# A change to a kernel

A Trainium2 kernel in raw Bass. Each change is traced through the code before it is run; then its result is given, and at the end why.

## The inputs

From the reference program:

~~~python
D_MODEL = 1024
BATCH = 1
SEQ = 2048
DEPTH = 1
DEC_BATCH = 8
DEC_SEQ = 4
PAST_LEN = 2048
PAGE_SIZE = 128
C_CONV = 512
CONV_W = 31
N_HEADS = 8
N_KV_HEADS = 4
HEAD_DIM = 64
Q_PER_KV = N_HEADS // N_KV_HEADS
ATTN_W = N_HEADS * HEAD_DIM
N_IDX_HEADS = 8
IDX_DIM = 64
TOPK_MAX = 256
Q_BLOCK = 128
N_GROUPS = 4
EXP_PER_GROUP = 8
N_EXPERTS = N_GROUPS * EXP_PER_GROUP
EXPERT_TOP_K = 2
D_EXPERT = 256
MOE_BLOCK = 128
DN_ALPHA = (2 * DEPTH) ** 0.25
DN_BETA = (8 * DEPTH) ** -0.25
LN_EPS = 1e-5
SPLIT_SIZES = (C_CONV, C_CONV, N_HEADS * HEAD_DIM, N_KV_HEADS * HEAD_DIM, N_KV_HEADS * HEAD_DIM,
               N_IDX_HEADS * IDX_DIM, IDX_DIM, N_IDX_HEADS, 2 * D_MODEL)
N_IN = sum(SPLIT_SIZES)
SPLIT_POINTS = tuple(np.cumsum(SPLIT_SIZES)[:-1].tolist())
kernel_name = 'hybrid_conformer_dsa_hmoe_step'
~~~

The reference program's inputs, by name, type and shape:

~~~text
x_prompt: float32 [1, 2048, 1024]
x_sample: float32 [8, 4, 1024]
cache_k: float32 [1, 160, 128, 4, 64]
cache_v: float32 [1, 160, 128, 4, 64]
cache_kidx: float32 [1, 160, 128, 64]
state_conv: float32 [1, 8, 30, 512]
page_table: int32 [8, 16]
w_in: float32 [1, 1024, 4680]
b_in: float32 [1, 4680]
conv_w: float32 [1, 31, 512]
conv_b: float32 [1, 512]
conv_ln_g: float32 [1, 512]
conv_ln_b: float32 [1, 512]
w_conv_out: float32 [1, 512, 1024]
w_attn_out: float32 [1, 512, 1024]
w_out: float32 [1, 1024, 1024]
ln1_g: float32 [1, 1024]
ln1_b: float32 [1, 1024]
router_group_w: float32 [1, 1024, 4]
router_group_b: float32 [1, 4]
router_expert_w: float32 [1, 1024, 32]
router_expert_b: float32 [1, 32]
w_gate: float32 [1, 32, 1024, 256]
w_up: float32 [1, 32, 1024, 256]
w_down: float32 [1, 32, 256, 1024]
ln2_g: float32 [1, 1024]
ln2_b: float32 [1, 1024]
~~~

## The kernel

This version passes the check below. Parts that the changes do not touch are left out, as marked.

~~~python
from contextlib import ExitStack
import concourse.bass as bass
from concourse import mybir
F32 = mybir.dt.float32
I32 = mybir.dt.int32
ALU = mybir.AluOpType
ACT = mybir.ActivationFunctionType
AX = mybir.AxisListType
P = 128
D = 1024
KD = D // P
T = 2048
DB, DS = 8, 4
S = DB * DS
TT = T + S
NT = T // P
# ... lines 17 to 20 left out
NH, NKV, HD = 8, 4, 64
NIH = 8
TOPK = 256
# ... lines 24 to 30 left out
class Chain:
    def __init__(self, eng, sem):
        self.eng, self.sem, self.count = eng, sem, 0
    def link(self, ins):
        self.count += 1
        ins.then_inc(self.sem, 1)
        self.eng.wait_ge(self.sem, self.count)
    def mark(self, ins):
        self.count += 1
        ins.then_inc(self.sem, 1)
# ... lines 41 to 58 left out
    def sb(self, name, shape, dt=F32):
        return self.ctx.enter_context(self.nc.sbuf_tensor(self.tag + name, shape, dt))
    def ps(self, name, shape, dt=F32):
        return self.ctx.enter_context(self.nc.psum_tensor(self.tag + "ps_" + name, shape, dt))
    def sem(self, name):
        self.sems.append(self.nc.alloc_semaphore(self.tag + name))
        return self.sems[-1]
# ... lines 66 to 100 left out
BLOCKS = list(column_blocks())
# ... lines 102 to 109 left out
EARLY_TILES = [2, 3, 4, 5, 6, 7]
# ... lines 111 to 116 left out
    at = 0
# ... lines 118 to 137 left out
def front(nc, c, arena, early, edges, kT, kiT, v_tok, wi_tok):
    early_round_at = dict(early_rounds())
    with Phase(nc, "p_") as ph:
# ... lines 141 to 180 left out
        both = ph.ps("kvw", [P, 2, 512])
# ... lines 182 to 216 left out
        with ph.block() as block:
            @block.sync
            def _(sp):
                w_in = c.inp["w_in"][0].rearrange("(k p) n -> p k n", p=P)
                def weights(n):
                    _, _, slot, _, col, rows, _ = BLOCKS[n]
# ... lines 223 to 286 left out
            def _(pool):
# ... lines 288 to 308 left out
                for n, half, slot, blk, col, rows, kind in BLOCKS:
# ... lines 310 to 315 left out
                    nc.gpsimd.tensor_tensor(w_lo[:, slot], w[:, slot], w_hi[:, slot].bitcast(F32), ALU.subtract).then_inc(w_split[slot], 1)
# ... lines 317 to 335 left out
                    if n == ROWS_AT + 2:
                        pool.wait_ge(u_kept, 2)
                        pool.dma_start(out["conv_prompt"][0, 0], utok[0:HIST]).then_inc(u_stored, 16)
                        for b in range(DB):
                            pool.dma_start(out["conv_sample"][0, b, HIST - DS:HIST], utok[S + b * DS:S + b * DS + DS]).then_inc(u_stored, 16)
# ... lines 341 to 350 left out
            def _(pe):
# ... lines 352 to 370 left out
                def product(n, tb, ks):
                    _, half, slot, _, _, rows, _ = BLOCKS[n]
# ... lines 373 to 406 left out
                def keep(t):
# ... lines 408 to 415 left out
                    nc.tensor.transpose(kw[0:n, 0:KI_ROWS], sti[:, t % 2, 0:n], c.ident[0:KI_ROWS, 0:KI_ROWS]).then_inc(t_turned, 1)
# ... lines 417 to 449 left out
                def early_dots(i):
# ... lines 451 to 456 left out
                    for x in range(2):
                        rows = slice(x * HD, x * HD + HD)
                        nc.tensor.matmul(both[:, x, 0:b - a], e_qi[rows, m, (t - 2) * P:(t - 1) * P], kiT[rows, a:b], start=True, stop=True).then_inc(e_full, 1)
# ... lines 460 to 509 left out
            def _(act):
# ... lines 511 to 517 left out
                def evict(n, tb):
                    _, half, slot, blk, _, rows, kind = BLOCKS[n]
# ... lines 520 to 529 left out
                    nc.scalar.activation(into[0:rows, tb * width:(tb + 1) * width], acc[slot][tb][0:rows, 0:width], func,
                                         bias=c.cols[0:rows, blk:blk + 1]).then_inc(acc_kept, 1)
                def store(n):
                    _, half, slot, _, col, rows, _ = BLOCKS[n]
                    first, tokens, _ = HALVES[half]
                    act.wait_ge(acc_kept, chunks_before(n + 1))
                    act.dma_start(c.featT[col:col + rows, first:first + tokens], stage[0:rows, slot, 0:tokens]).then_inc(stored[slot], 16)
# ... lines 537 to 558 left out
                def early_relu(i):
# ... lines 560 to 563 left out
                    nc.scalar.activation(e_relu[i % 2][:, :, 0:b - a], both[:, :, 0:b - a], ACT.Relu, scale=float(HD) ** -0.5).then_inc(e_kept, 1)
                def early_count(p):
# ... lines 566 to 570 left out
                    for k, t in enumerate(EARLY_GROUPS[g]):
# ... lines 572 to 574 left out
                        nc.scalar.activation((e_sure, e_edge)[(p + k) % 2][:, 0:(t + 1) * P], early_row(early, t), ACT.Sign, bias=e_mid[:, r, i:i + 1], scale=-1.0,
                                             accum_out=e_count[:, r, i:i + 1]).then_inc(e_counted, 1)
# ... lines 577 to 599 left out
                for n, half, slot, blk, col, rows, kind in BLOCKS:
                    for tb in range(HALVES[half][2]):
# ... lines 602 to 619 left out
                        if n == EARLY_AT and tb == 0:
                            act.wait_ge(e_turned, 1)
                            nc.scalar.activation(wi_tok[:, 2:8, :], kw[:, 0:6 * NIH].rearrange("p (t h) -> p t h", t=6), ACT.Identity,
                                                 scale=float(NIH) ** -0.5).then_inc(e_weighed, 1)
# ... lines 624 to 637 left out
            def _(dve):
                ch = Chain(dve, s_chain)
                def turn(half, j):
                    i, n = 2 * (8 * half + j), rows_in(half, j)
                    for h in range(2):
                        dve.wait_ge(x_hi_done, i + h + 1)
                        at = slice(j * P, j * P + n)
                        nc.vector.tensor_tensor(x_lo[:, 4 * h:4 * h + 4, at], turn_bank[(i + h) % 4].rearrange("p (k t) -> p k t", k=4)[:, :, 0:n],
                                                x_hi[:, 4 * h:4 * h + 4, at].bitcast(F32), ALU.subtract).then_inc(x_kept, 1)
# ... lines 647 to 669 left out
                def convolve(half, b):
# ... lines 671 to 685 left out
                    dve.sem_inc(conv_done, 1)
# ... lines 687 to 775 left out
                for half in range(2):
# ... lines 777 to 784 left out
                    if half:
# ... lines 786 to 790 left out
                        nc.vector.tensor_copy(utok[S:2 * S], kw[S:2 * S, :]).then_inc(u_kept, 1)
# ... lines 792 to 829 left out
BIG = 1e30
# ... lines 831 to 834 left out
    def __init__(self, ph, n, rows=P):
        self.low, self.width, self.mid, self.count, self.step, self.high, self.top, self.need = (
            ph.sb(f"th_{x}", [rows, n]) for x in ("low", "width", "mid", "count", "step", "high", "top", "need"))
# ... lines 838 to 849 left out
def search_end(ch, eng, th):
    ch.link(eng.tensor_scalar(th.width[:], th.width[:], 8.0, None, ALU.mult))
    ch.link(eng.tensor_tensor(th.high[:], th.low[:], th.width[:], ALU.add))
def select_row_tile(ch, nc, score, low, high, need, sure, edge, run):
    ch.link(nc.vector.tensor_scalar(sure, score, high, None, ALU.is_gt, ALU.add, accum_out=need))
# ... lines 855 to 870 left out
    for t, first, each in ((7, 0, 1), (4, 5, 2), (5, 10, 2), (2, 24, 1), (3, 30, 2)):
# ... lines 872 to 891 left out
    first, last = PACE[t] * part // 4, PACE[t] * (part + 1) // 4
# ... lines 893 to 895 left out
    at = sum(PACE[:t]) + first + places.index(i)
    return at % PIECES, at // PIECES
def dotted_in(g):
    for q, first in enumerate(DOTS_FROM):
# ... lines 900 to 969 left out
def attend_prompt(nc, c, early, edges, kT, kiT, v_tok, wi_tok):
    at = Counts()
    with Phase(nc, "q_") as ph:
# ... lines 973 to 975 left out
        sc_mem = ph.sb("sc", [P, 2, T])
        sc = [sc_mem[:, i] for i in range(2)] + [c.late[:, i * T:(i + 1) * T] for i in range(2)]
        relu = c.shared[:, 0:4096].rearrange("p (a x n) -> p a x n", a=2, x=2)
        junk_act = ph.sb("junk_act", [P, T], mybir.dt.bfloat16)
        sure, edge = ph.sb("sure", [P, T], mybir.dt.bfloat16), ph.sb("edge", [P, T], mybir.dt.bfloat16)
# ... lines 981 to 992 left out
        step = ph.sb("step", [P, 2])
        passed, under, over = ph.sb("passed", [P, HALVINGS]), ph.sb("under", [P, 2, HALVINGS + 1]), ph.sb("over", [P, 2, HALVINGS + 1])
        low, high, need = (ph.sb(n, [P, NT]) for n in ("low", "high", "need"))
# ... lines 996 to 1006 left out
        made, relu_used, range_ready, bound_ready, o_kept, chosen, mask_ready = (
            ph.sem(n) for n in ("made", "relu_used", "range_ready", "bound_ready", "o_kept", "chosen", "mask_ready"))
# ... lines 1009 to 1025 left out
        with ph.block() as block:
# ... lines 1027 to 1053 left out
            def _(pe):
                def dots(j, m, chunks):
                    if m == 0:
                        pe.wait_ge(qi_loaded[j % 2], 16 * (j // 2 + 1))
                    for k, (a, b) in list(enumerate(cuts(seek_length(j), 512)))[chunks]:
# ... lines 1059 to 1061 left out
                        for x in range(2):
                            rows = slice(x * HD, x * HD + HD)
                            nc.tensor.matmul(ps_s[k % 2][:, 512 * x:512 * x + b - a], qi_st[rows, j % 2, m, :], kiT[rows, a:b],
                                             start=True, stop=True).then_inc(s_full[k % 2], 1)
                def scores(g, u):
# ... lines 1067 to 1074 left out
                    for k0, k1 in cuts(b - a, 512):
                        for x in range(2):
                            rows = slice(x * HD, x * HD + HD)
# ... lines 1078 to 1153 left out
            def _(act):
# ... lines 1155 to 1181 left out
                def exp(g, x):
# ... lines 1183 to 1188 left out
                    nc.scalar.activation(row, row, ACT.Exp, bias=negmax[:, g % 2, x:x + 1], scale=SM_SCALE,
                                         accum_out=total[:, t % 2, g % 4, x:x + 1]).then_inc(exp_done, 1)
                def count_y(g, i):
# ... lines 1192 to 1196 left out
                    nc.scalar.activation(junk_act[:, 0:n], sc_row(j)[:, 0:n], ACT.Sign, bias=mid[:, j % 4, r:r + 1], scale=-1.0,
                                         accum_out=count[:, j % 4, r:r + 1]).then_inc(counted[1], 1)
# ... lines 1199 to 1247 left out
            def _(dve):
# ... lines 1249 to 1267 left out
                def bracket(j):
# ... lines 1269 to 1272 left out
                    nc.vector.tensor_reduce(most[:, j:j + 1], row[:, 0:n - TOPK + 1], AX.X, ALU.max).then_inc(range_ready, 1)
                def count_x(j, r):
                    n = seek_length(j)
                    dve.wait_ge(mid_ready[0], j // 2 * HALVINGS + r + 1)
                    nc.vector.tensor_scalar(junk_dve[:, 0:n], sc_row(j)[:, 0:n], mid[:, j % 4, r:r + 1], None, ALU.is_ge, ALU.add,
                                            accum_out=count[:, j % 4, r:r + 1]).then_inc(counted[0], 1)
                def choose(j, stage):
                    n = seek_length(j)
                    score, s, e = sc_row(j)[:, 0:n], sure[:, 0:n], edge[:, 0:n]
                    if stage == 0:
                        if j:
                            dve.wait_ge(mask_ready, j)
                        dve.wait_ge(bound_ready, j + 1)
                        ch.mark(nc.vector.tensor_reduce(low[:, j:j + 1], under[:, j % 2], AX.X, ALU.max))
                        ch.link(nc.vector.tensor_reduce(high[:, j:j + 1], over[:, j % 2], AX.X, ALU.min))
                        ch.link(nc.vector.tensor_scalar(s, score, high[:, j:j + 1], None, ALU.is_le, ALU.add, accum_out=need[:, j:j + 1]))
                    elif stage == 1:
                        ch.mark(nc.vector.tensor_scalar(need[:, j:j + 1], need[:, j:j + 1], float(TOPK - n), None, ALU.add))
                        ch.link(nc.vector.tensor_scalar(e, score, low[:, j:j + 1], None, ALU.is_lt))
                    elif stage == 2:
                        ch.link(nc.vector.tensor_tensor_scan(score, s, e, 0.0, ALU.add, ALU.subtract))
                    else:
                        nc.vector.scalar_tensor_tensor(e, score, need[:, j:j + 1], e, ALU.is_gt, ALU.max).then_inc(chosen, 1)
# ... lines 1296 to 1305 left out
                def masked(g, u, heads=(0, 1)):
# ... lines 1307 to 1310 left out
                    if g % 4 == 0 and u == 0 and TILES[t] in SEEK:
                        dve.wait_ge(mask_ready, SEEK.index(TILES[t]) + 1)
# ... lines 1313 to 1386 left out
            def _(pool):
# ... lines 1388 to 1393 left out
                def narrow(j, r):
# ... lines 1395 to 1398 left out
                    nc.gpsimd.tensor_scalar(mid[:, j % 4, r + 1:r + 2], mid[:, j % 4, r:r + 1], step[:, j % 2:j % 2 + 1], width[:, j % 4, r + 1:r + 2],
                                            ALU.add, ALU.subtract).then_inc(mid_ready[j % 2], 1)
                def bounds(j):
# ... lines 1402 to 1411 left out
                    pool.sem_inc(bound_ready, 1)
                def finish(j):
# ... lines 1414 to 1416 left out
                    nc.gpsimd.tensor_scalar(sc_row(j)[:, 0:n], sure[:, 0:n], -HUGE, 0.0, ALU.mult, ALU.add).then_inc(mask_ready, 1)
# ... lines 1418 to 1451 left out
    at = [c.late[:, i * D:(i + 1) * D] for i in (0, 1, 2, 3, 4, 6, 7)]
# ... lines 1453 to 1459 left out
        at = c.late[:, 5 * D:6 * D]
# ... lines 1461 to 1464 left out
def load_sample_queries(sp, c):
    q = SampleQueries(c)
    for x in range(2):
        half = slice(x * HD, (x + 1) * HD)
# ... lines 1469 to 1475 left out
    sp.dma_start(q.kTn, c.featT[COL_K:COL_V, T:TT].rearrange("(g p) t -> p g t", p=P)).then_inc(c.new_loaded, 16)
def index_rows_of(c, bp):
    return c.shared[:, 2048 * bp:2048 * bp + 2048].rearrange("p (x n) -> p x n", x=2)
# ... lines 1479 to 1484 stand in the diff
HB = P // 2
NHB = (2 * TT - NE) // HB + NE
NBLK = (NHB + 1) // 2
NCUT = (TT + HB - 1) // HB
KR = 14
EARLY_ROUNDS = 12
# ... lines 1491 to 1497 stand in the diff
PV_AT = (MIX_SLOTS + 17, MIX_SLOTS + 35)
NORM_AT = (MIX_SLOTS + 25, MIX_SLOTS + 43)
OT_AT = (MIX_SLOTS + 26, MIX_SLOTS + 44)
# ... lines 1501 to 1503 left out
class Sample:
    def __init__(self, ph):
        self.sc = ph.sb("sc", [S, LS])
        self.selT = ph.sb("selT", [S, 2, P])
        self.own_kv = ph.sb("own_kv", [P, NKV])
        self.th = ThresholdMemory(ph, 1, S)
def rounds_at(pos):
    if pos is None or pos >= MIX_SLOTS:
        return []
    doubled = 2 * MIX_SLOTS - MIX_ROUNDS
    return [pos] if pos < doubled else [2 * pos - doubled, 2 * pos - doubled + 1]
class FirstInputs:
    def __init__(self, ph):
# ... lines 1517 to 1523 left out
        self.wide = ph.sb("wide", [P, 2 * LS])
# ... lines 1525 to 1527 left out
NR = 4
def first_rows(first):
    return first.wide[:, 0:NR * D].rearrange("p (k n) -> p k n", k=NR)
def prepare(nc, c, mem, y_s, room, branch_weights, first):
    with Phase(nc, "n_") as ph:
        samples = SampleQueries(c)
        kin, qraw, kTn, wcol = samples.kin, samples.raw, samples.kTn, samples.wcol
        sm = ph.sb("sm", [P, 2, LS])
        qis = ph.sb("qis", [P, DB, NIH, DS])
        qbd = ph.sb("qbd", [P, DB, 2, NH, DS])
        dots = ph.sb("dots", [P, 2, LS])
        wsel = ph.sb("wsel", [P, 2, S])
# ... lines 1540 to 1571 left out
        with ph.block() as block:
            @block.sync
            def _(sp):
# ... lines 1575 to 1577 left out
                for g in range(2):
# ... lines 1579 to 1581 left out
                    if g == 0:
                        sp.dma_start(first_rows(first), c.inp["w_out"][0].rearrange("(k p) n -> p k n", p=P)[:, 0:NR]).then_inc(first.wo_loaded, 16)
# ... lines 1584 to 1591 left out
            def _(pool):
# ... lines 1593 to 1608 left out
                nc.gpsimd.affine_select(out=own, in_=own, compare_op=ALU.is_ge, fill=0.0, base=0, pattern=[[-32, 4], [-8, NKV]], channel_multiplier=1).then_inc(own_made, 1)
                pool.wait_ge(own_made, 1)
                nc.gpsimd.affine_select(out=own, in_=own, compare_op=ALU.is_ge, fill=0.0, base=7, pattern=[[32, 4], [8, NKV]], channel_multiplier=-1).then_inc(own_made, 1)
# ... lines 1612 to 1720 left out
            def _(act):
# ... lines 1722 to 1729 left out
                def relu_new():
                    act.wait_ge(dots_full, 40)
                    nc.scalar.activation(dots[:, :, 2048:LS], pD[0][:, 0:2 * DS].rearrange("p (g n) -> p g n", g=2), ACT.Relu, scale=IDX_SCALE).then_inc(dots_kept, 1)
# ... lines 1733 to 1743 left out
                def count(r):
                    act.wait_ge(mid_ready, r + 1)
                    nc.scalar.activation(junk, mem.sc[:], ACT.Sign, bias=mem.th.mid[:], scale=-1.0, accum_out=mem.th.count[:]).then_inc(counted, 1)
# ... lines 1747 to 1763 left out
            def _(dve):
# ... lines 1765 to 1772 left out
                def queries():
# ... lines 1774 to 1780 left out
                    dve.sem_inc(q_ready, 1)
# ... lines 1782 to 1788 left out
                def weights():
                    dve.wait_ge(sel_turned, 1)
                    dve.wait_ge(w_loaded, 128)
                    for g in range(2):
                        nc.vector.tensor_scalar(wsel[:, g, :], pD[1][:, g * S:(g + 1) * S], wcol[:, g:g + 1], float(NIH) ** -0.5, ALU.mult, ALU.mult).then_inc(sel_ready, 1)
# ... lines 1794 to 1806 left out
                def keep_new(g):
                    dve.wait_ge(n_full, 4 * g + 4)
                    nc.vector.tensor_copy(sm[:, g, 2048:LS], pss[:, 0:DS]).then_inc(n_kept, 1)
                def keep_sums():
# ... lines 1811 to 1814 left out
                    nc.vector.tensor_copy(mem.sc[:, 2048:LS], pD[0][0:S, 0:DS]).then_inc(sum_kept[0], 1)
                def bounds():
# ... lines 1817 to 1822 left out
                    dve.sem_inc(mid_ready, 1)
                def narrow(r):
                    dve.wait_ge(counted, r + 1)
                    search_round(ch, nc.vector, mem.th, [(0, 1, SIGNS_LEFT, ALU.is_le)])
                    dve.sem_inc(mid_ready, 1)
# ... lines 1828 to 1845 left out
                for u in range(6, 32):
                    keep(u)
                    if u == 7:
                        bounds()
                    if scored_after(u) is not None:
# ... lines 1851 to 1857 left out
def mix(nc, c, mem, y_s, room, wc, wa, branch_weights, first, logits, pk):
    NB = T // 512
    items = [ORDER[4 * b:4 * b + 4] if b < LAST_BLOCK else ORDER[4 * b:] for b in range(NB)]
    with Phase(nc, "x2_") as ph:
        wo = room
        sm = ph.sb("sm", [P, LS])
        gain, bias = ph.sb("gain", [P, D]), ph.sb("bias", [P, D])
        rb = ph.sb("rb", [P, NL])
        wo_hi, wo_lo = (ph.sb(n, [P, NR, D], F32R) for n in ("wo_hi", "wo_lo"))
        mT_hi, mT_lo = (ph.sb(n, [P, NR, 512], F32R) for n in ("mT_hi", "mT_lo"))
        ms_hi, ms_lo = (ph.sb(n, [P, NR, S], F32R) for n in ("ms_hi", "ms_lo"))
        wr = first.wr
        oT, o_loaded, g_loaded = first.oT, first.o_loaded, first.g_loaded
        oT_s = ph.sb("oT_s", [P, CB, S])
# ... lines 1872 to 1877 left out
        mT = c.shared[:, 2 * D:2 * D + (KD - NR) * 512].rearrange("p (k t) -> p k t", k=KD - NR)
# ... lines 1879 to 1882 left out
        gs = sm[:, 0:512].rearrange("p (f t) -> p f t", t=S)
        gates_s, prod_s = sm[:, 512:1024], sm[:, 1024:1536]
        mT_s = sm[:, 1536:1792].rearrange("p (k t) -> p k t", t=S)
        work = ph.sb("work", [P, (SLOTS + 1) * P])
# ... lines 1887 to 1898 stand in the diff
        pC = ph.ps("C", [P, 2, 512])
        pX, pS = ph.ps("X", [P, 512]), ph.ps("S", [P, 512])
        o_weights, affine, made, x_loaded = (ph.sem(n) for n in ("o_weights", "affine", "made", "x_loaded"))
# ... lines 1902 to 1905 left out
        sm_loaded, mask_ready, mask_full, mask_used, max_ready, exp_done, p_turned, p_kept, v_used, vnew_loaded, pv_done, so_ready, so_turned, so_kept = (
            ph.sem(n) for n in ("sm_loaded", "mask_ready", "mask_full", "mask_used", "max_ready", "exp_done", "p_turned", "p_kept", "v_used", "vnew_loaded",
                                "pv_done", "so_ready", "so_turned", "so_kept"))
        gs_loaded, gs_turned, gs_kept, sb_full, prod_done, st_full, ms_done = (
# ... lines 1910 to 1915 stand in the diff
        def turned_into(n, h):
            return pB[1] if h and n % 4 != 3 and n < NT else pX
        def mask_bank(g, i):
            return pS if g == 0 else pX if i < 2 else pB[0]
        def step_of(start, n, pos):
            for g in range(2):
                if pos is not None and start[g] <= pos < start[g] + n[g]:
# ... lines 1923 to 1926 left out
        with ph.block() as block:
            @block.sync
            def _(sp):
# ... lines 1930 to 1955 left out
                for b in range(NB):
                    for f in range(2, KD):
                        if f + GS - 2 < KD:
                            gate(b, f + GS - 2)
                        if b and f == 3:
# ... lines 1961 to 1966 stand in the diff
                    if b == 0:
                        sp.dma_start(sm[:], c.s_raw[0]).then_inc(sm_loaded, 16)
                    if b < LAST_BLOCK:
# ... lines 1970 to 1976 left out
                        sp.dma_start(gs, c.featT[COL_G:N_IN, T:TT].rearrange("(f p) t -> p f t", p=P)).then_inc(gs_loaded, 16)
                    for m, t in enumerate(items[b]):
                        residual(n)
# ... lines 1980 to 1985 stand in the diff
                        n += 1
                store(n - 1)
                sp.wait_ge(x1_stored[0], 16 * (NT // 2 + 1))
                sp.wait_ge(x1_stored[1], 16 * (NT // 2))
            @block.gpsimd
            def _(pool):
                v_rows = c.inp["cache_v"][0].rearrange("n (a s) h d -> (n a) (s h d)", s=2)
                def values(k):
                    g, i = k // 8, k % 8
# ... lines 1995 to 2001 stand in the diff
                def new_values(g):
                    if g:
                        pool.wait_ge(pv_done, 4)
# ... lines 2005 to 2016 left out
                def split(b, f):
                    pool.wait_ge(m_hi_done, NR * b + f + 1)
                    nc.gpsimd.tensor_tensor(mT_lo[:, f], raw[:, f % 2], mT_hi[:, f].bitcast(F32), ALU.subtract).then_inc(m_split, 1)
# ... lines 2020 to 2024 left out
                for b in range(NB):
                    for f in range(KD):
                        if f < NR:
                            split(b, f)
                        if b == 0 and f == NR:
                            pool.wait_ge(first.s_stored[1], 16)
                            pool.dma_start(rb[:, 0:NG], c.inp["router_group_b"].to_broadcast([P, NG])).then_inc(affine, 16)
# ... lines 2032 to 2037 stand in the diff
                        sample(place_of(b, m, 0))
                        pool.wait_ge(var_ready, n + 1)
                        nc.gpsimd.tensor_tensor(mv[0:r, 1:2], mv[0:r, 1:2], eps[0:r], ALU.pow).then_inc(rstd_ready, 1)
                        sample(place_of(b, m, 1))
                        n += 1
            @block.tensor
            def _(pe):
# ... lines 2045 to 2056 stand in the diff
                        if g:
                            pe.wait_ge(so_kept, 2)
                        pe.wait_ge(mask_used, 5 + 5 * g)
                    else:
                        pe.wait_ge(p_kept, 5 * g + t)
                    if t == 4:
                        m = nc.tensor.transpose(pS[0:DS, 0:P], sm[:, 2048:LS], c.ident[:])
                    else:
                        p = sm[:, 0:2048].rearrange("r (p s) -> r s p", s=SLOTS)
                        for s in range(4):
                            m = nc.tensor.transpose(pS[:, s * P:(s + 1) * P], p[:, 4 * t + s, :], c.ident[:])
                    m.then_inc(p_turned, 1)
                def values(g, i):
# ... lines 2070 to 2073 left out
                    for s in range(2):
                        for b in range(4):
                            m = nc.tensor.matmul(pS[32 * b:32 * b + 32, 0:2 * P], pT[:, 2 * i + s, 32 * b:32 * b + 32], vv[:, k % 2, b, s * 2 * P:(s + 1) * 2 * P],
# ... lines 2077 to 2079 left out
                    if i == 7:
                        pe.wait_ge(vnew_loaded, 16 * (g + 1))
                        for b in range(4):
                            nc.tensor.matmul(pS[32 * b:32 * b + 32, 0:2 * P], pT[0:DS, SLOTS, 32 * b:32 * b + 32], vnew[:, b, :], start=False, stop=True).then_inc(pv_done, 1)
                def turn_sample(g):
                    pe.wait_ge(so_ready, g + 1)
                    for x in range(2):
                        nc.tensor.matmul(pS[x * HD:(x + 1) * HD, 0:P], so[:], c.ident[:], start=True, stop=True).then_inc(so_turned, 1)
                def turn_gates():
                    pe.wait_ge(gs_loaded, 16)
                    for j in range(4):
                        for q in range(4):
                            m = nc.tensor.matmul(pB[0][32 * q:32 * q + 32, j * P:(j + 1) * P], gs[:, 4 * q + j, :], c.ident[:], start=True, stop=True)
# ... lines 2093 to 2105 left out
                def turn_products():
                    pe.wait_ge(prod_done, 1)
                    for q in range(4):
                        if q:
                            pe.wait_ge(st_full, q)
                        for j in range(4):
                            rows = slice(32 * q, 32 * q + 32)
                            at = 256 * (q // 2) + 32 * (4 * (q % 2) + j)
                            m = nc.tensor.matmul(pB[0][:, at:at + S], prod_s[rows, j * P:(j + 1) * P], c.ident[rows, rows], start=True, stop=True)
# ... lines 2115 to 2120 stand in the diff
                        turn_probs(*step_of(TURN_AT, (5, 5), pos))
                    if step_of(PV_AT, (8, 8), pos):
                        values(*step_of(PV_AT, (8, 8), pos))
# ... lines 2124 to 2142 left out
                def out(n, h):
# ... lines 2144 to 2149 left out
                    at, half = slice(s * P, s * P + r), slice(h * 512, (h + 1) * 512)
                    for k in range(NR):
# ... lines 2152 to 2155 left out
                    for k in range(NR, KD):
                        x = mT[:, k - NR, at] if t < NT else mT_s[:, k, :]
                        m = nc.tensor.matmul(sums_of(n)[0:r, h, :], x, wo[:, k - NR, half], start=False, stop=(k == KD - 1))
                    if h:
                        m.then_inc(c_full, 1)
                def turn(n, h):
# ... lines 2162 to 2168 left out
                    else:
                        pe.wait_ge(x_kept, 2 * n + (1 if turned_into(n, 1) is pX else 0))
# ... lines 2171 to 2183 left out
                for b in range(NB):
# ... lines 2185 to 2196 left out
                    pe.wait_ge(m_split, NR * b + NR)
                    if b == 0:
                        pe.wait_ge(o_weights, 16)
                        pe.wait_ge(wo_split, NR)
# ... lines 2201 to 2216 left out
            def _(act):
                def sample(pos):
                    for r in rounds_at(pos):
                        if r:
                            act.wait_ge(mid_ready, r)
                        nc.scalar.activation(sure, mem.sc[:], ACT.Sign, bias=mem.th.mid[:], scale=-1.0, accum_out=mem.th.count[:]).then_inc(counted, 1)
                    if step_of(EXP_AT, (1, 1), pos):
                        g = step_of(EXP_AT, (1, 1), pos)[0]
                        act.wait_ge(max_ready, g + 1)
                        nc.scalar.activation(sm[:], sm[:], ACT.Exp, bias=negmax[:, g:g + 1], scale=SM_SCALE, accum_out=total[:, g:g + 1]).then_inc(exp_done, 1)
                    if step_of(TURN_AT, (5, 5), pos):
# ... lines 2228 to 2231 left out
                        if t == 4:
                            nc.scalar.copy(pT[0:DS, SLOTS, :], pS[0:DS, 0:P]).then_inc(p_kept, 1)
                        else:
                            nc.scalar.copy(pT[:, 4 * t:4 * t + 4, :], pS[:].rearrange("p (s r) -> p s r", s=4)).then_inc(p_kept, 1)
                    if step_of(OT_AT, (1, 1), pos):
                        g = step_of(OT_AT, (1, 1), pos)[0]
                        act.wait_ge(so_turned, 2 * g + 2)
                        for x in range(2):
                            half = slice(x * HD, (x + 1) * HD)
                            src = pS[half, 0:P].rearrange("d (b k x q) -> d x k b q", b=4, k=CB, x=2)[:, x]
# ... lines 2242 to 2259 left out
                for b in range(NB):
                    for f in range(KD):
# ... lines 2262 to 2265 left out
                        if b == 0 and f == 0:
                            for k in range(NR):
                                round_weights(k)
                        sample(16 * b + f)
                        if f < NR:
# ... lines 2271 to 2279 left out
                keep(n - 1, 1)
            @block.vector
            def _(dve):
# ... lines 2283 to 2304 stand in the diff
                        dve.wait_ge(sm_loaded, 16 * (g + 1))
                    dve.wait_ge(mask_full, 5 * g + i + 1)
                    first = -3e38 if i == 0 else top[:, g, i - 1:i]
                    ch.link(nc.vector.tensor_tensor_reduce(sm[:, k0:k0 + w], mask_bank(g, i)[:, 0:w], sm[:, k0:k0 + w], 1.0, first, ALU.add, ALU.max, top[:, g, i:i + 1]))
                    dve.sem_inc(mask_used, 1)
                    if i == 4:
                        nc.vector.tensor_scalar(negmax[:, g:g + 1], top[:, g, i:i + 1], -SM_SCALE, None, ALU.mult).then_inc(max_ready, 1)
                def normalise(g):
# ... lines 2313 to 2318 left out
                    ch.link(nc.vector.tensor_scalar(so[:], pS[:, 0:HD], part[:, 0:1], None, ALU.mult))
                    for kv in range(1, NKV):
                        ch.link(nc.vector.scalar_tensor_tensor(so[:], pS[:, kv * HD:(kv + 1) * HD], part[:, kv:kv + 1], so[:], ALU.mult, ALU.add))
                    dve.sem_inc(so_ready, 1)
                def sample(pos):
                    for r in rounds_at(pos):
# ... lines 2325 to 2332 stand in the diff
                        normalise(step_of(NORM_AT, (1, 1), pos)[0])
                    if pos == SBRANCH_AT:
                        dve.wait_ge(gs_kept, 1)
                        dve.wait_ge(sb_full, 4)
                        nc.vector.tensor_tensor(prod_s, pB[0], gates_s, ALU.mult).then_inc(prod_done, 1)
                def split_weights(k):
                    dve.wait_ge(wo_hi_done, k + 1)
                    nc.vector.tensor_tensor(wo_lo[:, k], wo_raw[:, k], wo_hi[:, k].bitcast(F32), ALU.subtract).then_inc(wo_split, 1)
                for k in range(NR):
# ... lines 2342 to 2348 left out
                for b in range(NB):
                    for f in range(KD):
                        i = 8 * b + f
                        dve.wait_ge(g_loaded[i % GS], 48 * (i // GS + 1))
                        ch.mark(nc.vector.tensor_tensor(t1[:], conv_b[i % GS], gates[i % GS][:, 0, :], ALU.mult))
# ... lines 2354 to 2356 left out
                        if f < NR and NR * b + f >= 2:
                            dve.wait_ge(m_split, NR * b + f - 1)
                        dst = raw[:, f % 2] if f < NR else mT[:, f - NR, :]
# ... lines 2360 to 2371 left out
                    for m, t in enumerate(items[b]):
# ... lines 2373 to 2387 left out
                        dve.sem_inc(c_kept, 1)
# ... lines 2389 to 2394 left out
                        if STURN_AT == place_of(b, m, 1):
# ... lines 2396 to 2400 left out
                            nc.vector.tensor_tensor(ms_lo[:], mT_s[:, 0:NR], ms_hi[:].bitcast(F32), ALU.subtract).then_inc(ms_done, 1)
# ... lines 2402 to 2407 left out
                        dve.sem_inc(x1_ready, 1)
# ... lines 2409 to 2459 left out
        self.rows = ph.sb("rows", [P, 2, D])
# ... lines 2461 to 2471 left out
def gather_rows(pool, c, w, slot_tok, j):
    pool.indirect_dma_start(w.rows[:, j % 2, :], None, c.x1, bass.IndirectOffsetOnAxis(ap=slot_tok[:, j:j + 1], axis=0)).then_inc(w.x_loaded[j % 2], 16)
# ... lines 2474 to 2490 left out
def route(nc, c, logits, pk, gate, place, slot_tok, tables, last, w):
    expert_of, weight_slot, is_new = tables
    BF16 = mybir.dt.bfloat16
    with Phase(nc, "r_") as ph:
        wk = PickWork(ph, 1)
        both = ph.sb("both", [P, NTL, NE], BF16)
# ... lines 2497 to 2522 left out
        with ph.block() as block:
# ... lines 2524 to 2531 left out
            def _(pool):
# ... lines 2533 to 2538 left out
                nc.gpsimd.affine_select(out=square, in_=square, compare_op=ALU.is_gt, fill=0.0, base=0, pattern=[[1, P]], channel_multiplier=-1).then_inc(below_made, 1)
# ... lines 2540 to 2553 left out
            def _(pe):
# ... lines 2555 to 2567 left out
                nc.tensor.matmul(pe_row[0:1, 0:NHB], exc[:], c.ident[0:NHB, 0:NHB], start=True, stop=True).then_inc(row_full, 1)
# ... lines 2569 to 2576 left out
            def _(dve):
# ... lines 2578 to 2583 left out
                dve.sem_inc(m_ready, 1)
                ch.link(nc.vector.tensor_tensor(ratio[:], pk.tops[:, 1], pk.tops[:, 0], ALU.subtract))
                dve.sem_inc(e_ready, 1)
# ... lines 2587 to 2597 left out
                nc.vector.tensor_scalar(exc[:], exc[:], float(NE - 1), None, ALU.min).then_inc(exc_ready, 1)
# ... lines 2599 to 2609 left out
                dve.sem_inc(tables_ready, 1)
# ... lines 2611 to 2624 left out
                for a in range(2):
                    for t0, t1 in parts:
# ... lines 2627 to 2630 left out
                        dve.sem_inc(places_ready, 1)
# ... lines 2632 to 2638 left out
                nc.vector.tensor_scalar(slot_tok[:], pslot[:, 0:NBLK], float(MIDDLE), None, ALU.add).then_inc(slots_known, 1)
def experts(nc, c, slot_tok, tables, place, last, w):
    weight_slot = tables[1]
    with Phase(nc, "e_") as ph:
# ... lines 2643 to 2655 left out
        x_turned, x_kept, gu_full, sg_done, h_done, h_turned, h_kept, y_full, seen, gub_used, gub_kept, db_kept, seen_sp, seen_dve = (
            ph.sem(n) for n in ("x_turned", "x_kept", "gu_full", "sg_done", "h_done", "h_turned", "h_kept", "y_full", "seen", "gub_used", "gub_kept",
                                "db_kept", "seen_sp", "seen_dve"))
# ... lines 2659 to 2661 left out
        with ph.block() as block:
            @block.sync
            def _(sp):
                def gate_up(j, a):
                    sp.wait_ge(gu_full, 2 * j + 2)
                    sp.sem_inc(seen_sp, 1)
                    for x in range(2):
                        load_gate_up(sp, c, w, tables, 2 * j + x, a + x)
                def down(j, a):
                    sp.wait_ge(y_full, 4 * j - 4)
                    sp.sem_inc(seen_sp, 1)
# ... lines 2673 to 2686 left out
                for j in range(NBLK - 4, NBLK):
# ... lines 2688 to 2692 left out
                    if j == NBLK - 4:
                        sp.wait_ge(x_turned, 2 * NBLK + 4)
                        sp.dma_start(w.rows[:, 0, :], c.inp["ln2_g"].to_broadcast([P, D])).then_inc(w.affine_loaded, 16)
                        sp.dma_start(w.rows[:, 1, :], c.inp["ln2_b"].to_broadcast([P, D])).then_inc(w.affine_loaded, 16)
# ... lines 2697 to 2715 left out
            def _(pe):
                pe.sem_inc(x_turned, 4)
                pe.sem_inc(gu_full, 4)
# ... lines 2719 to 2725 left out
                def up(slot, j, s, turn):
# ... lines 2727 to 2730 left out
                    pe.sem_inc(seen, 1)
# ... lines 2732 to 2749 left out
                def down(slot, j, s, turn):
# ... lines 2751 to 2754 left out
                    for h in range(2):
                        pe.wait_ge(y_kept[h], j + 1)
                        pe.sem_inc(seen, 1)
# ... lines 2758 to 2782 left out
            def _(act):
                act.sem_inc(x_kept, 2)
                act.sem_inc(y_kept[1], 1)
# ... lines 2786 to 2813 left out
            def _(dve):
                dve.sem_inc(h_done, 2)
                dve.sem_inc(y_kept[0], 1)
# ... lines 2817 to 2865 left out
def combine(nc, c, gate, place, last, w):
    rows = [min(P, TT - t * P) for t in range(NTL)]
    H = D // 2
    with Phase(nc, "o_") as ph:
# ... lines 2870 to 2879 left out
        with ph.block() as block:
# ... lines 2881 to 2900 left out
            def _(act):
                def diagonal(t):
# ... lines 2903 to 2905 left out
                    for a in range(2):
                        nc.scalar.activation(diag[0:n, t % ZS, a, :], c.ident[0:n, :], ACT.Identity, scale=gate[0:n, a, t:t + 1]).then_inc(diag_made, 1)
                def square(t):
# ... lines 2909 to 2912 left out
                    nc.scalar.activation(squares[0:n, :], z(t)[0:n, :], ACT.Square, bias=mean[0:n, t:t + 1], accum_out=var[0:n, t:t + 1]).then_inc(var_ready, 1)
# ... lines 2914 to 2944 left out
            def _(dve):
                def sum_up(t):
# ... lines 2947 to 2950 left out
                    nc.vector.scalar_tensor_tensor(z(t)[0:n, :], z(t)[0:n, :], ALPHA, pZ[t % ZS][0:n].rearrange("p h d -> p (h d)"), ALU.mult, ALU.add,
                                                   accum_out=total[0:n, t:t + 1]).then_inc(summed, 1)
# ... lines 2953 to 2981 left out
def build(nc, inp, out, upto=99, skip=()):
# ... lines 2983 to 2993 left out
    with Phase(nc, "g_") as g:
# ... lines 2995 to 3001 left out
        c.ident = g.sb("ident", [P, P])
# ... lines 3003 to 3005 left out
        with Phase(nc, "a_") as ph:
# ... lines 3007 to 3010 left out
            edges = ph.sb("edges", [P, 2, len(EARLY_TILES)])
# ... lines 3012 to 3061 left out
~~~

## The check

Each version is built for the chip and then run in the instruction-level simulator with its race detector on. The run must end, and the outputs must be finite and agree with the reference within bounds. A version can fail by a data race, a semaphore race, a deadlock, NaN or inf, wrong values, a read of memory that it has not written, or a refusal by the build. The simulator fills memory that was never written with NaN and refuses most reads of bytes that still belong to an earlier tile. The race detector takes semaphore waits and drains, with what follows from them, as order. Queue order serves between TensorE's matmuls and transposes, except in the row-tile case below; on another engine it does not order a compute instruction's write after an earlier compute instruction's read, whatever the distance. It also counts as data races, when nothing orders them, two engines on one PSUM bank and 32-partition quadrant, reads included; two matmuls from different row tiles of one tiling mode into one bank and quadrant; and two Pool instructions in which different Q7 cores both read or both write the same 16 partitions, the cores being counted from each operand's start partition. A wait on an engine's compute instruction covers its earlier compute instructions. Most reads of SBUF or PSUM bytes last written under another tensor's name are refused, padding included.

## Change 1, to the kernel above

~~~diff
--- before.py
+++ after.py
@@ -1479,6 +1479,7 @@
 LS = 2048 + DS
 CHUNKS = [(i * 512, 512) for i in range(4)] + [(2048, DS)]
 SLOTS = 16
+LQ = LS // 4
 NG, NE, EPG, F = 4, 32, 8, 256
 NL = NG + NE
 NTL = NT + 1
@@ -1491,7 +1492,7 @@
 FIRST_ROUND = 8
 MIX_ROUNDS = ROUNDS - EARLY_ROUNDS
 MIX_SLOTS = 14
-SELECT_AT = MIX_SLOTS
+ENDS_AT, TALLY_AT, CHOOSE_AT = MIX_SLOTS - 1, MIX_SLOTS, MIX_SLOTS + 1
 MASK_AT = (MIX_SLOTS + 6, MIX_SLOTS + 24)
 EXP_AT = (MIX_SLOTS + 11, MIX_SLOTS + 29)
 TURN_AT = (MIX_SLOTS + 12, MIX_SLOTS + 30)
@@ -1887,12 +1888,14 @@
         vv = first.wide[:, 0:4096].rearrange("p (a b n) -> p a b n", a=2, b=4)
         pT = work[:].rearrange("p (s r) -> p s r", s=SLOTS + 1)
         sure = work[0:S, 0:LS]
-        edge, run = (first.wide[0:S, i * LS:(i + 1) * LS] for i in range(2))
+        part_sc, part_sure, part_edge, part_run = (first.wide[:, i * LQ:(i + 1) * LQ] for i in range(4))
+        same_row, later_part = (first.wide[:, 4 * LQ + i * P:4 * LQ + (i + 1) * P] for i in range(2))
+        edges, part_edges = ph.sb("edges", [S, 2]), ph.sb("part_edges", [P, 2])
+        part_count, part_need = ph.sb("part_count", [P, 1]), ph.sb("part_need", [P, 1])
         wo_raw = first_rows(first)
         vnew = ph.sb("vnew", [DS, 4, 2 * P])
         wk = PickWork(ph, 4)
         so = c.shared[:, 4096:4096 + HD]
-        bounds = ph.sb("bounds", [S, 1])
         top, negmax, total, part = ph.sb("top", [P, 2, len(CHUNKS)]), ph.sb("negmax", [P, 2]), ph.sb("total", [P, 2]), ph.sb("part", [P, NKV])
         AB = ph.ps("AB", [P, 4, 512])
         pB = [AB[:, 2 + i, :] for i in range(2)]
@@ -1910,6 +1913,8 @@
             ph.sem(n) for n in ("gs_loaded", "gs_turned", "gs_kept", "sb_full", "prod_done", "st_full", "ms_done"))
         v_loaded = [ph.sem(f"v_loaded{i}") for i in range(2)]
         mid_ready, counted = ph.sem("mid_ready"), ph.sem("counted")
+        parts_loaded, edges_ready, edges_loaded, tables_made, tallied, tally_full, parts_masked = (
+            ph.sem(n) for n in ("parts_loaded", "edges_ready", "edges_loaded", "tables_made", "tallied", "tally_full", "parts_masked"))
         wo_hi_done, wo_split, m_hi_done, m_split = (ph.sem(n) for n in ("wo_hi_done", "wo_split", "m_hi_done", "m_split"))
         def sums_of(n):
             return pC if n % 2 else AB[:, 0:2, :]
@@ -1961,6 +1966,9 @@
                             store(n - 1)
                         if b == 0 and f == 3:
                             sp.dma_start(wo[:], w_out[:, NR:KD]).then_inc(o_weights, 16)
+                            sp.wait_ge(wo_split, NR)
+                            for q in range(4):
+                                sp.dma_start(part_sc[q * S:(q + 1) * S, :], mem.sc[:, q * LQ:(q + 1) * LQ]).then_inc(parts_loaded, 16)
                         if 16 * b + f > TURN_AT[0] + 4 >= 16 * b + f - 1:
                             sp.wait_ge(p_turned, 5)
                             sp.dma_start(sm[:], c.s_raw[1]).then_inc(sm_loaded, 16)
@@ -1980,6 +1988,14 @@
                         if m:
                             store(n - 1)
                         for pos in (16 * b + 8 + 2 * m, 16 * b + 9 + 2 * m):
+                            if pos == ENDS_AT:
+                                sp.wait_ge(edges_ready, 1)
+                                for q in range(4):
+                                    sp.dma_start(part_edges[q * S:(q + 1) * S, :], edges[:]).then_inc(edges_loaded, 16)
+                            if pos == CHOOSE_AT:
+                                sp.wait_ge(parts_masked, 1)
+                                for q in range(4):
+                                    sp.dma_start(mem.sc[:, q * LQ:(q + 1) * LQ], part_sc[q * S:(q + 1) * S, :]).then_inc(mask_ready, 16)
                             if pos - 1 == TURN_AT[0] + 4:
                                 sp.wait_ge(p_turned, 5)
                                 sp.dma_start(sm[:], c.s_raw[1]).then_inc(sm_loaded, 16)
@@ -1995,7 +2011,7 @@
                     if k >= 2:
                         pool.wait_ge(v_used, 4 * (k - 1))
                     else:
-                        pool.wait_ge(mask_ready, 1)
+                        pool.wait_ge(mask_ready, 64)
                     for b in range(4):
                         pool.indirect_dma_start(vv[:, k % 2, b, :], None, v_rows,
                                                 bass.IndirectOffsetOnAxis(ap=c.row8[:, i, 4 * g + b:4 * g + b + 1], axis=0)).then_inc(v_loaded[k % 2], 16)
@@ -2032,6 +2048,15 @@
                             pool.dma_start(rb[:, NG:NL], c.inp["router_expert_b"].to_broadcast([P, NE])).then_inc(affine, 16)
                             pool.dma_start(gain[:], c.inp["ln1_g"].to_broadcast([P, D])).then_inc(affine, 16)
                             pool.dma_start(bias[:], c.inp["ln1_b"].to_broadcast([P, D])).then_inc(affine, 16)
+                            pool.wait_ge(wo_split, NR)
+                            nc.gpsimd.memset(later_part[:], 0.0).then_inc(tables_made, 1)
+                            pool.wait_ge(tables_made, 1)
+                            for q in range(4):
+                                rows = slice(q * S, (q + 1) * S)
+                                for to in range(4):
+                                    nc.gpsimd.tensor_copy(same_row[rows, to * S:(to + 1) * S], c.ident[rows, rows]).then_inc(tables_made, 1)
+                                    if to > q:
+                                        nc.gpsimd.tensor_copy(later_part[rows, to * S:(to + 1) * S], c.ident[rows, rows]).then_inc(tables_made, 1)
                         sample(16 * b + f)
                     for m, t in enumerate(items[b]):
                         r = rows_of(t)
@@ -2045,12 +2070,17 @@
                 def mask_chunk(g, i):
                     k0, w = CHUNKS[i]
                     if g == 0 and i == 0:
-                        pe.wait_ge(mask_ready, 1)
+                        pe.wait_ge(mask_ready, 64)
                     if 5 * g + i:
                         pe.wait_ge(mask_used, 5 * g + i)
                     if g and i == 0:
                         pe.wait_ge(r_kept, 8)
                     nc.tensor.matmul(mask_bank(g, i)[:, 0:w], mem.selT[:, g], mem.sc[:, k0:k0 + w], start=True, stop=True).then_inc(mask_full, 1)
+                def tally():
+                    pe.wait_ge(tables_made, 23)
+                    pe.wait_ge(tallied, 1)
+                    nc.tensor.matmul(pS[:, 0:1], same_row[:], part_count[:], start=True, stop=False)
+                    nc.tensor.matmul(pS[:, 0:1], later_part[:], part_run[:, LQ - 1:LQ], start=False, stop=True).then_inc(tally_full, 1)
                 def turn_probs(g, t):
                     if t == 0:
                         pe.wait_ge(exp_done, g + 1)
@@ -2115,6 +2145,8 @@
                             if j == 3:
                                 m.then_inc(st_full, 1)
                 def sample(pos):
+                    if pos == CHOOSE_AT:
+                        tally()
                     if step_of(MASK_AT, (5, 5), pos):
                         mask_chunk(*step_of(MASK_AT, (5, 5), pos))
                     if step_of(TURN_AT, (5, 5), pos):
@@ -2283,22 +2315,25 @@
                 ch = Chain(dve, s_chain)
                 th = mem.th
                 ch.link(nc.vector.memset(logits[:], 0.0))
-                def select(step):
-                    if step == 0:
-                        search_end(ch, nc.vector, th)
-                        ch.link(nc.vector.tensor_scalar(sure, mem.sc[:], th.high[:], None, ALU.is_gt, ALU.add, accum_out=bounds[:]))
-                    elif step == 1:
-                        ch.mark(nc.vector.tensor_scalar(bounds[:], bounds[:], -1.0, float(TOPK), ALU.mult, ALU.add))
-                        ch.link(nc.vector.scalar_tensor_tensor(edge, mem.sc[:], th.low[:], sure, ALU.is_ge, ALU.subtract))
-                    elif step == 2:
-                        ch.link(nc.vector.tensor_tensor_scan(run, edge, edge, 0.0, ALU.add, ALU.max))
-                    elif step == 3:
-                        ch.link(nc.vector.scalar_tensor_tensor(edge, run, bounds[:], edge, ALU.is_le, ALU.mult))
-                    elif step == 4:
-                        ch.link(nc.vector.scalar_tensor_tensor(sure, edge, -1.0, sure, ALU.add, ALU.add))
-                    elif step == 5:
-                        ch.link(nc.vector.tensor_scalar(mem.sc[:], sure, BIG, None, ALU.mult))
-                        dve.sem_inc(mask_ready, 1)
+                def end_search():
+                    search_end(ch, nc.vector, th)
+                    ch.mark(nc.vector.tensor_copy(edges[:, 0:1], th.low[:]))
+                    ch.link(nc.vector.tensor_copy(edges[:, 1:2], th.high[:]))
+                    dve.sem_inc(edges_ready, 1)
+                def tally():
+                    dve.wait_ge(parts_loaded, 64)
+                    dve.wait_ge(edges_loaded, 64)
+                    ch.link(nc.vector.tensor_scalar(part_sure, part_sc, part_edges[:, 1:2], None, ALU.is_gt, ALU.add, accum_out=part_count[:]))
+                    ch.link(nc.vector.scalar_tensor_tensor(part_edge, part_sc, part_edges[:, 0:1], part_sure, ALU.is_ge, ALU.subtract))
+                    ch.link(nc.vector.tensor_tensor_scan(part_run, part_edge, part_edge, 0.0, ALU.add, ALU.max))
+                    dve.sem_inc(tallied, 1)
+                def choose():
+                    dve.wait_ge(tally_full, 1)
+                    ch.link(nc.vector.tensor_scalar(part_need[:], pS[:, 0:1], -1.0, float(TOPK), ALU.mult, ALU.add))
+                    ch.link(nc.vector.scalar_tensor_tensor(part_edge, part_run, part_need[:], part_edge, ALU.is_le, ALU.mult))
+                    ch.link(nc.vector.scalar_tensor_tensor(part_sure, part_edge, -1.0, part_sure, ALU.add, ALU.add))
+                    ch.link(nc.vector.tensor_scalar(part_sc, part_sure, BIG, None, ALU.mult))
+                    dve.sem_inc(parts_masked, 1)
                 def mask_chunk(g, i):
                     k0, w = CHUNKS[i]
                     if i == 0:
@@ -2325,8 +2360,12 @@
                         dve.wait_ge(counted, r + 1)
                         search_round(ch, nc.vector, th, [(0, 1, SIGNS_LEFT, ALU.is_le)])
                         dve.sem_inc(mid_ready, 1)
-                    if pos is not None and SELECT_AT <= pos < SELECT_AT + 6:
-                        select(pos - SELECT_AT)
+                    if pos == ENDS_AT:
+                        end_search()
+                    if pos == TALLY_AT:
+                        tally()
+                    if pos == CHOOSE_AT:
+                        choose()
                     if step_of(MASK_AT, (5, 5), pos):
                         mask_chunk(*step_of(MASK_AT, (5, 5), pos))
                     if step_of(NORM_AT, (1, 1), pos):
~~~

### Trace

1. Hunks in order.
- `LQ = LS // 4` = 2052 / 4 = 513.
- `SELECT_AT` becomes `ENDS_AT` = 13, `TALLY_AT` = 14, `CHOOSE_AT` = 15.
- `edge`, `run` go. New views of `first.wide`: `part_sc`, `part_sure`, `part_edge`, `part_run` (513 columns each, 0..2051), `same_row` (2052..2179), `later_part` (2180..2307). Small tensors `edges`, `part_edges`, `part_count`, `part_need` come in; `bounds` goes.
- Seven new semaphores.
- SP at b=0, f=3: wait `wo_split`, four DMAs `mem.sc` to `part_sc`, `parts_loaded` +16 each.
- SP at pos 13: four DMAs `edges` to `part_edges`. At pos 15: four DMAs `part_sc` back to `mem.sc`, `mask_ready` +16 each.
- Pool `values`: `mask_ready` wait 1 becomes 64.
- Pool at b=0, f=4: memset `later_part`, then copies of `c.ident` blocks, counted on `tables_made`.
- PE: `mask_ready` wait 64; new `tally`, two matmuls into `pS[:, 0:1]`.
- PE `sample` calls `tally` at pos 15.
- DVE: `select` replaced by `end_search`, `tally`, `choose`, and their call sites.

2. Do the new views overwrite live weights in `first.wide`? `wo_raw` = `first_rows(first)` covers columns 0..4095, so it overlaps every new view. DVE `split_weights` reads it and increments `wo_split`, after waiting `wo_hi_done`, which covers the earlier rounding read. SP has `sp.wait_ge(wo_split, NR)` and Pool has `pool.wait_ge(wo_split, NR)` before their first writes. DVE's own writes follow `dve.wait_ge(parts_loaded, 64)`. All views share the one tensor name, and 2308 lies below 4104. Those waits order the overwrite.

3. Count of `tables_made`. The memset gives 1, `same_row` 4 × 4 = 16, `later_part` with to > q 3 + 2 + 1 + 0 = 6. Total 23, matching `pe.wait_ge(tables_made, 23)`. The wait for 1 is by Pool itself before any further increment is issued, so only the memset can meet it. All 16 blocks of `same_row` are written; `later_part` is fully zeroed first.

4. The Pool copies, trip by trip. After `pool.wait_ge(tables_made, 1)` there is no wait inside either loop.
- q=0, to=0: read `c.ident[0:32, 0:32]`, write `same_row[0:32, 0:32]`. Operands start at partition 0, so cores 0 and 1 serve partitions 0-15 and 16-31.
- q=0, to=1: the same read, writes to `same_row[0:32, 32:64]` and `later_part[0:32, 32:64]`, the same cores on the same partitions.
- q=1, to=0: operands start at partition 32. Counted from the start, cores 0 and 1 serve partitions 32-47 and 48-63.
- q=3, to=3: start 96, partitions 96-127, cores 0 and 1.
Among the copies, a given partition group is always reached from the same start, hence by the same core, and different q touch different partitions. The written columns are disjoint. The copies do not clash with each other.

5. Copies against the memset. The memset starts at partition 0, so core 2 writes partitions 32-47 of `later_part`; the copy q=1, to=2 writes them with core 0. The Trainium skill, "GPSIMD Engine Reference", warns that consecutive Pool instructions are no barrier between cores. Here `pool.wait_ge(tables_made, 1)` stands between the two.

6. Copies against neighbouring Pool instructions. Before them: `split(0, 3)` writes `mT_lo[:, 3]` and reads `raw` and `mT_hi` on all 128 partitions from start 0, with `.then_inc(m_split, 1)`. The wait on the memset covers this earlier instruction. After them: `sample(4)` to `sample(7)`, then the `ALU.pow` on `mv[0:r, 1:2]` behind `pool.wait_ge(var_ready, n + 1)`, start 0. That instruction reads partitions 32-47 with core 2, where copy q=1 read `c.ident` with core 0. Is it ordered after the copies? Pool does not wait for `tables_made` 23; only PE does, at pos 15, after the tiles of pos 8 to 13. So the pow for n=0 has no wait on the copies. The check's rule names the same 16 partitions; the bytes differ (`mv`, `eps` against `c.ident`, `first.wide`). If the rule goes by partitions alone this pair is a race; if it needs the same bytes, as a data race between accesses to the same memory does, it is not. The point stays a possible fault.

7. `mem.sc`. The scatter DMAs only read it, beside ACT's reading in the search rounds. The write-back at pos 15 follows `parts_masked`, which follows `counted`. With `doubled = 28 - MIX_ROUNDS`, pos 13 gives the last round `MIX_ROUNDS - 1`; DVE waits `counted` for it, narrows, and only then runs `end_search`, since the rounds loop precedes `if pos == ENDS_AT`. The DMA reads are covered through `parts_loaded` 64. Readers wait `mask_ready` 64 = 4 × 16, the full count. `vv` overwrites `first.wide` only after that wait, which also follows `tally_full`.

8. DVE chains. `ch.mark` then `ch.link` in `end_search` wait for both copies before `edges_ready`. In `tally` and `choose` each instruction is linked, so the rewrite of `part_edge` follows the scan's read. All operands start at partition 0; one PSUM input only. `part_run` is not written again after PE reads it.

9. Bank `pS`. PE `tally` at pos 15 is placed before `mask_chunk(0, 0)` at pos 20, which writes `pS` after `mask_ready` 64, so after DVE's read in `choose`. The printed uses of `pS` (mask, turn, values) all come at pos 20 or later. The router uses `r_kept`; which bank it takes is left out. The first matmul has `start=True` and the second adds onto the same column; one fp32 output column of 128 partitions fits a bank. The Trainium skill, "TensorE: Matmul & The Clock Gate", states no lower bound on moving columns.

10. Values. Partition q·32+s holds part q of row s. Output partition to·32+s gets the sum over all q of `part_count` plus, for q < to, the last `part_run` of part q. With 0/1 edges, add then max gives a running count. `part_need` = 256 − sure − earlier edges, and `part_run <= part_need` equals the old global test. The mask is unchanged in meaning.

11. Deadlock? SP blocks at pos 13 (b=0, m=2) on `edges_ready` and at pos 15 (m=3) on `parts_masked`. At that point it has issued `residual` for the tile and `store(n - 1)`. DVE `tally` at pos 14 needs `parts_loaded`, issued by SP at f=3, and `edges_loaded`, issued straight after SP's wait. DVE `choose` at pos 15 needs PE to reach pos 15; PE before it needs tiles up to n=3, which need DVE work placed before DVE's own pos 15 if both engines place the slot alike. The calls of `sample` in the PE and DVE tile loops are left out. SP's wait on `wo_split` at f=3 needs only `split_weights`, which DVE runs before its gate loop, with `round_weights` at ACT's f=0; gates for the first f were issued earlier. No cycle shows in the printed lines.

12. Weighing. Counts 23 and 64 agree, the overlap with `wo_raw` is closed by the `wo_split` waits, and the values match the old selection. No fault is certain. The riskiest new access is the Pool copy at start partitions 32 and 64 over memset bytes, closed by `pool.wait_ge(tables_made, 1)`. Possible faults, in rank: the Pool partition rule of step 6, then a cycle at pos 15, then a clash on `pS`. The forecast is a pass.

Verdict before the run: it passes the check (chance of passing: 62 in 100).

### Result

The version failed with a data race.

~~~text
RaceCondition: Serialization hazard (Pool instruction with Q7 core 0 reading SBUF partitions 32-47 then Pool instruction with Q7 core 2 reading SBUF partitions 32-47): the earlier instruction is Pool instruction #810 and engine Pool is only synchronized with Pool instructions through #797 when the current instruction issues; two Q7 cores both reading, or both writing, the same 16 SBUF partitions at the same time can corrupt data and hang the Pool engine (seen on trn2 hardware). Make the Pool engine wait for the earlier instruction's completion before it issues the current one.
Earlier instruction:
I-19402 :  PL TensorCopy out=[dt.float32@y_wide_set+133604:[[4104, 32], [1, 32]]] in=[dt.float32@g_ident_set+4128:[[128, 32], [1, 32]]]  update:S[x2_tables_made]++1
Current instruction:
I-19413 :  PL TensorTensor wait:S[x2_var_ready]>=1 out=[dt.float32@x2_mv_set+1:[[2, 128], [1, 1]]] in=[dt.float32@x2_mv_set+1:[[2, 128], [1, 1]], dt.float32@x2_eps_set:[[1, 128], [1, 1]]] op=AluOpType.pow  update:S[x2_rstd_ready]++1
~~~

## Trying a fix

Step 6 holds. Copy #810 is q=1, to=3 into `later_part`: core 0, start 32. Pool is synchronized only through #797, the memset thirteen instructions earlier, when the `ALU.pow` reads partitions 32-47 with core 2. Pool must wait for its last copy before later compute.

~~~diff
--- before.py
+++ after.py
@@ -2058,4 +2058,5 @@
                                     if to > q:
                                         nc.gpsimd.tensor_copy(later_part[rows, to * S:(to + 1) * S], c.ident[rows, rows]).then_inc(tables_made, 1)
+                            pool.wait_ge(tables_made, 23)
                         sample(16 * b + f)
                     for m, t in enumerate(items[b]):
~~~

One memset, sixteen `same_row` copies and six `later_part` copies make 23, so the new wait covers every copy before the `pow` and any later `split`, for reads and writes alike. Nothing but Pool's own issued instructions feeds it, so it adds no cycle. What remains is a fault the first one hid: SP's order of waits at pos 13 and 15, or a left-out user of `pS`. A pass is more likely than not. Chance of passing: 77 in 100.

The patched version passed the check.

The run confirms that waiting for all 23 increments clears the report, though the patched version was not run on a chip. The patch cures the fault: the wait is real order, and it reaches the copies at starts 64 and 96 as well. It gives up the overlap of the copies with the Pool work that follows them. The run shows no fault at pos 13 or 15 or on `pS`.

## Why change 1 failed

The rule is in the check's text and in the message: two Pool instructions may not both read, or both write, the same 16 partitions through different Q7 cores without a wait or an explicit drain between them, whatever the bytes. Before the change, the printed Pool compute instructions of `mix` all started at partition 0, so each partition kept its core. The message reports corruption and hangs on trn2; this kernel was not run on a chip.

The trace in hindsight. Step 6 found the pair and noted that "the pow for n=0 has no wait on the copies". It then weakened it: "if it needs the same bytes, as a data race between accesses to the same memory does, it is not." That need for shared bytes was assumed. The check's wording names only "the same 16 partitions" and includes two reads, which a same-byte hazard never covers.

Step 12 then said "No fault is certain" and named the memset overlap as the riskiest access, which step 5 had already closed. The open item of step 6 should have decided the forecast as a failure.

The counts 23 and 64 recount correctly. The possible cycle at pos 15 and the clash on `pS` lie in lines that the patched version keeps, so the check found neither there.

To carry over. When a change adds Pool compute instructions whose operands start at another partition than those of the Pool work before or after them, look for pairs in which both read, or both write, the same 16 partitions through different cores. In each such pair Pool must be ordered behind the earlier instruction's completion before it issues the later one, whichever of the two is new. The check counts the pair even on unrelated tensors and even for two reads, and a wait by another engine alone does not serve.
